# A change to a kernel

A Trainium2 kernel in Tile. Each change is traced through the code before it is run; then its result is given, and at the end why.

## The inputs

From the reference program:

~~~python
D_MODEL = 1024
BATCH = 1
SEQ = 256
DEPTH = 2
GRID_W = 64
CTX_LEN = 256
HEAD_DIM = 64
ROPE_THETA = 10000.0
A_HEADS = 8
A_KV_HEADS = 2
Q_BLOCK = 128
NA_HEADS = 8
NA_WIN_R = 8
NA_WIN_C = 16
ML_HEADS = 4
ML_HEAD_DIM = 128
ML_CHUNK = 64
N_BRANCH = 3
BRANCH_W = 512
N_GROUPS = 4
EXPERTS_PER_GROUP = 8
N_EXPERTS = N_GROUPS * EXPERTS_PER_GROUP
TOP_K = 2
D_EXPERT = 256
EPS = 1e-6
NEG_INF = -1e30
IN_SPLITS = (
    A_HEADS * HEAD_DIM, A_KV_HEADS * HEAD_DIM, A_KV_HEADS * HEAD_DIM,
    NA_HEADS * HEAD_DIM, NA_HEADS * HEAD_DIM, NA_HEADS * HEAD_DIM,
    ML_HEADS * ML_HEAD_DIM, ML_HEADS * ML_HEAD_DIM, ML_HEADS * ML_HEAD_DIM, ML_HEADS * ML_HEAD_DIM,
    2 * 2 * ML_HEADS,
    N_BRANCH * D_MODEL,
)
IN_WIDTH = sum(IN_SPLITS)
kernel_name = 'hybrid_gqa_natten_mlstm_hmoe_dit'
_drawn_inputs = setup_inputs
def setup_inputs(seed: int = 0) -> dict:
    key = jax.random.key(seed)
    ks = jax.random.split(key, 24)
    f32 = jnp.float32
    nrm = lambda k, shape, s: jax.random.normal(k, shape, f32) * s
    b_ml_i = nrm(ks[11], (DEPTH, 2, ML_HEADS), 0.1)
    b_ml_f = 3.0 + 3.0 * jax.random.uniform(ks[12], (DEPTH, 2, ML_HEADS), f32)
    return {
        'x': nrm(ks[0], (BATCH, SEQ, D_MODEL), 1.0),
        'c': nrm(ks[1], (BATCH, D_MODEL), 1.0),
        'ctx': nrm(ks[2], (BATCH, CTX_LEN, D_MODEL), 1.0),
        'c_ctx': nrm(ks[3], (D_MODEL,), 1.0),
        'w_mod': nrm(ks[4], (DEPTH, D_MODEL, 6 * D_MODEL), 0.5 * D_MODEL ** -0.5),
        'b_mod': nrm(ks[5], (DEPTH, 6 * D_MODEL), 0.02),
        'g_norm': 1.0 + nrm(ks[6], (DEPTH, 2, D_MODEL), 0.02),
        'w_in': nrm(ks[7], (DEPTH, D_MODEL, IN_WIDTH), D_MODEL ** -0.5),
        'b_merge': nrm(ks[8], (DEPTH, N_BRANCH, D_MODEL), 0.02),
        'g_qk': 1.0 + nrm(ks[9], (DEPTH, 4, HEAD_DIM), 0.02),
        'rpb': nrm(ks[10], (DEPTH, NA_HEADS, 2 * NA_WIN_R - 1, 2 * NA_WIN_C - 1), 0.1),
        'b_mlstm': jnp.stack([b_ml_i, b_ml_f], axis=2),
        'g_ml': 1.0 + nrm(ks[13], (DEPTH, ML_HEADS * ML_HEAD_DIM), 0.02),
        'w_branch': nrm(ks[14], (DEPTH, N_BRANCH, BRANCH_W, D_MODEL), BRANCH_W ** -0.5),
        'w_out': nrm(ks[15], (DEPTH, D_MODEL, D_MODEL), D_MODEL ** -0.5),
        'w_group': nrm(ks[16], (DEPTH, D_MODEL, N_GROUPS), D_MODEL ** -0.5),
        'b_group': nrm(ks[17], (DEPTH, N_GROUPS), 0.01),
        'w_router': nrm(ks[18], (DEPTH, D_MODEL, N_EXPERTS), D_MODEL ** -0.5),
        'b_router': nrm(ks[19], (DEPTH, N_EXPERTS), 0.01),
        'w_gate_up': nrm(ks[20], (DEPTH, N_EXPERTS, D_MODEL, 2 * D_EXPERT), D_MODEL ** -0.5),
        'w_down': nrm(ks[21], (DEPTH, N_EXPERTS, D_EXPERT, D_MODEL), D_EXPERT ** -0.5),
    }
def setup_inputs(seed=0):
    import zlib
    import numpy as np
    out = dict(_drawn_inputs(seed))
    spreads = {}
    factors = {'g_norm': 3.071,
     'b_merge': 8.0,
     'g_qk': 8.0,
     'rpb': 8.0,
     'g_ml': 8.0,
     'b_group': 8.0,
     'b_router': 7.69}
    for name, (base, spread) in spreads.items():
        noise = np.random.default_rng([zlib.crc32(name.encode()), seed]).standard_normal(out[name].shape)
        drawn = base * np.exp(spread * noise) if base else spread * noise
        out[name] = jnp.asarray(drawn.astype(out[name].dtype))
    for name, factor in factors.items():
        out[name] = (out[name] * factor).astype(out[name].dtype)
    return out
~~~

## The kernel

This version passes the check below. Parts that the changes do not touch are left out, as marked.

~~~python
from contextlib import ExitStack
import numpy as np
import concourse.bass as bass
import concourse.tile as tile
from concourse import mybir
from concourse._compat import with_exitstack
from concourse.masks import make_identity
F32 = mybir.dt.float32
F32R = mybir.dt.float32r
BF16 = mybir.dt.bfloat16
I32 = mybir.dt.int32
AF = mybir.ActivationFunctionType
ALU = mybir.AluOpType
AX = mybir.AxisListType
PSUM = bass.MemoryType.PSUM
DEPTH = 2
D = 1024
LAT = 256
CTX = 256
N = LAT + CTX
KT = D // 128
EPS = 1e-6
# ... lines 23 to 29 stand in the diff
    def __init__(self, tiles, per):
        self.tiles, self.per = tiles, per
    def __getitem__(self, k):
        return self.tiles[k // self.per][:, k % self.per]
@with_exitstack
def tile_backbone(ctx: ExitStack, tc: tile.TileContext, T, out):
    nc = tc.nc
    const = ctx.enter_context(tc.tile_pool(name="const", bufs=1))
    slab = ctx.enter_context(tc.tile_pool(name="slab", bufs=1))
    wp = ctx.enter_context(tc.tile_pool(name="wp", bufs=1))
    tp = ctx.enter_context(tc.tile_pool(name="tp", bufs=1))
    ps = ctx.enter_context(tc.tile_pool(name="ps", bufs=1, space=PSUM))
    cnt = [0]
# ... lines 43 to 49 stand in the diff
        t = slab.tile([128, 2048], dtype, tag=tag, name=nm(tag), bufs=SB[tag])
        v = t[:, :n]
        if len(shape) == 2:
            v = v.rearrange("p (a b) -> p a b", b=shape[1])
        elif len(shape) == 3:
            v = v.rearrange("p (a b c) -> p a b c", b=shape[1], c=shape[2])
        return v
    def t2(shape, dtype=F32, tag="t2", bufs=4):
        return tp.tile([128] + list(shape), dtype, tag=tag, name=nm(tag), bufs=bufs)
    def bank(tag, bufs):
        return ps.tile([128, 512], F32, tag=tag, name=nm(tag), bufs=bufs)
    def pmm():
        return bank("mm", 4)
    def pat():
        return bank("at", 2)
    def ptr():
        return bank("tr", 1)
    def transposed(dst, src, use=None):
        dst, src = (x if isinstance(x, list) else [x] for x in (dst, src))
# ... lines 69 to 78 left out
    def pao():
        return bank("ao", 1)
    def a2(shape, dtype=F32):
        return t2(shape, dtype, tag="a2", bufs=4)
    stream = ["p"]
    def small(shape, dtype=F32, tag=None, bufs=1):
        n = int(np.prod(shape))
        w = max(n, 8)
        if tag is None:
            if n <= 8:
                tag, bufs, w = "s1" + stream[0], (12 if stream[0] == "p" else 2), 8
            else:
                tag, bufs, w = "sm" + stream[0], (7 if stream[0] == "p" else 4), 32
        t = tp.tile([128, w], dtype, tag=tag, name=nm(tag), bufs=bufs)
        v = t[:, :n]
        if len(shape) == 2:
            v = v.rearrange("p (a b) -> p a b", b=shape[1])
        elif len(shape) == 3:
            v = v.rearrange("p (a b c) -> p a b c", b=shape[1], c=shape[2])
        return v
    ctile = {}
    def cst(name, shape, dtype=F32):
# ... lines 101 to 103 left out
    ident = cst("ident", [128])
# ... lines 105 to 107 left out
    def load(name, shape, src, eng=None):
        t = cst(name, shape)
        (eng or nc.gpsimd).dma_start(t, src)
        return t
# ... lines 112 to 114 left out
    X = [None]
    def load_x(src, tag, nt, eng=nc.scalar):
        X[0] = slabs(tag, nt)
        n = X[0].per
        for i, t in enumerate(X[0].tiles):
            eng.dma_start(t, src[:, n * i:n * i + n, :nt])
    bmerge = load("bmerge", [DEPTH, 3, KT], T["bmerge"])
    gml = load("gml", [DEPTH, 4], T["gml"])
    gqkT = load("gqkT", [DEPTH, 4], T["gqkT"])
    bml = load("bml", [DEPTH, 16], T["bml"].partition_broadcast(128))
    cmask = load("cmask", [64], T["cmask"])
    mmask = cst("mmask", [2, 2, 256], BF16)
    nc.gpsimd.dma_start(mmask, T["mmask"])
    tri = t2([4, 128], tag="t2")
# ... lines 129 to 135 stand in the diff
        out=before, in0=iota8.unsqueeze(1).to_broadcast([128, 8, 8]), in1=iota8.unsqueeze(2).to_broadcast([128, 8, 8]),
        op=ALU.is_lt)
    iota32 = load("iota32", [32], T["iota32"])
    iotap = load("iotap", [1], T["iotap"])
    id32 = cst("id32", [32], F32R)
    nc.vector.tensor_copy(id32, tri[:, 2, 0:32])
    tribs = cst("tribs", [128], BF16)
    nc.vector.tensor_copy(tribs, tri[:, 3])
    onesb = cst("onesb", [128], BF16)
    nc.vector.memset(onesb, 1.0)
    powm = cst("powm", [8])
    nc.vector.memset(powm, -0.5)
    hbm = cst("hbm", [DEPTH, 3, KT])
# ... lines 149 to 153 left out
    th = small([KT, 2])
    nc.scalar.activation(th, cT, AF.Tanh, bias=0.0, scale=0.5)
    c2 = small([KT, 2])
    nc.vector.scalar_tensor_tensor(c2, th, 1.0, cT, op0=ALU.add, op1=ALU.mult)
    nc.vector.tensor_scalar(cpad[:, 0:16].rearrange("p (k v) -> p k v", v=2), c2, 0.5, None, op0=ALU.mult)
    WB = 3
    def wraw(src, shape):
        t = wp.tile([128, 2048], F32, tag="wraw", name=nm("wraw"), bufs=WB)
        v = t[:, :shape[0] * shape[1]].rearrange("p (a b) -> p a b", b=shape[1])
        nc.sync.dma_start(v, src)
        return v
# ... lines 165 to 171 left out
        for src in pieces:
            hi = wp.tile([128, 1024], F32R, tag="whi", name=nm("whi"), bufs=3)
            lo = wp.tile([128, 1024], F32R, tag="wlo", name=nm("wlo"), bufs=3)
# ... lines 175 to 182 left out
    modT = [cst(f"modT{l}", [48, 2]) for l in range(DEPTH)]
# ... lines 184 to 187 left out
        for kk in range(2):
# ... lines 189 to 198 left out
        nc.vector.tensor_reduce(dst, view, axis=AX.X, op=ALU.add)
# ... lines 200 to 204 left out
        for _ in range(n):
            if len(mods) > stop:
                mod_chunk(*mods.pop(0), acc)
    class Stats:
        def __init__(self, nt, split=True):
# ... lines 210 to 224 left out
        def cols(self, p):
# ... lines 226 to 247 left out
    def norm_scale(l, which, ks):
        part = 0 if which == 0 else 3
# ... lines 250 to 256 left out
    def modulate(l, which, k, A, dst, xk, r, nt):
        part = 0 if which == 0 else 3
        xn = a2([512])
        (nc.gpsimd if k % 2 else nc.vector).tensor_tensor(out=xn[:, :nt], in0=xk[:, :nt], in1=r[:, :nt], op=ALU.mult)
        for v_ in range(nt // 256):
# ... lines 262 to 276 left out
    def slabs(tag, nq, dtype=F32):
        per = 2048 // nq
        return Slabs([s8(tag, [per, nq], dtype) for _ in range(KT // per)], per)
    def split_psum(hi, lo, p):
        nc.scalar.copy(hi, p)
        nc.vector.tensor_sub(lo, p, hi.bitcast(F32))
    def prep(src):
        return wsplit(wraw(src, [KT, 256]), [KT, 256])
    def mixers(l, need_ctx, xsrc, stats):
# ... lines 286 to 288 left out
        def scaled(ks, A=None):
# ... lines 290 to 296 left out
        def shifted(ks, A=None):
# ... lines 298 to 328 left out
        if l == 0:
# ... lines 330 to 342 left out
                nc.sync.dma_start(x.tiles[i // 2][:, 2 * (i % 2):2 * (i % 2) + 2], T["xT"][:, 2 * i:2 * i + 2])
            wm = {4: mod_w(4, "h")}
            w0 = wraw(win[12], [KT, 256])
# ... lines 346 to 399 left out
        def proj_t(src, ntt, wid=256):
# ... lines 401 to 417 left out
        def proj_f(src, nt, use, hh=hh, hl=hl):
# ... lines 419 to 461 left out
        def to_T(parts, H, dst, gain, lat_gain):
            for p in range(H // 2):
                q = pmm()
                for t in range(2 * len(parts)):
                    src = parts[t // 2][:, t % 2, 2 * p:2 * p + 2, :].rearrange("p h d -> p (h d)")
# ... lines 467 to 487 left out
        def attention(qT, kTv, vof, bias, yh, yl):
            def part(p, o, lat):
                k0, nkt = (0, 4) if lat else (2, 2)
                q0, nk = 128 * k0, 128 * nkt
                for qt in range(2):
                    PT = tp.tile([128, 2, 4, 128], F32, tag="PT", name=nm("PT"), bufs=PTB)
                    q = slice(q0 + 128 * qt, q0 + 128 * qt + 128)
                    S = [pat()[:, :nk] for _ in range(2)]
# ... lines 496 to 505 left out
                    if lat:
                        P = [a2([512]) for _ in range(2)]
                    else:
                        P = a2([512])
                        P = [P[:, 0:256], P[:, 256:512]]
# ... lines 511 to 542 left out
        def merge(br, yh, yl, G=None):
            for c in range(4):
                wb = wsplit(wraw(T["wbr"][l, br, c], [4, 256]), [4, 256])
                def branch(i, g):
                    f = 2 * c + i
                    bp = pmm()
                    cc = slice(128 * i, 128 * i + 128)
# ... lines 550 to 607 left out
        nc.scalar.activation(ab, ab, AF.Exp, bias=0.0, scale=-1.0)
        nc.scalar.activation(ab, ab, AF.Ln, bias=1.0, scale=1.0)
# ... lines 610 to 642 left out
        def gate_rows(h):
            nG[h] = tp.tile([128, 2, 512], F32, tag="PT", name=nm("nG"), bufs=PTB)
            for d in range(2):
                gp = pao()
# ... lines 647 to 655 left out
        def scan_tiles(h, lat):
# ... lines 657 to 659 left out
            W = s8(("y", "y", "mg")[unit[0] % 3], [2, 2, 512])
# ... lines 661 to 678 left out
            for j in range(2):
                t = tb + j
                S = pat() if lat else Sb[:, 256 * j:256 * j + 256]
# ... lines 682 to 694 left out
            for j in range(2):
                P = W[:, j, 0, :nk]
# ... lines 697 to 780 left out
        def bias(p, qt):
# ... lines 782 to 792 left out
        w0 = []
# ... lines 794 to 799 left out
        xT = X[0]
# ... lines 801 to 808 left out
        for c in range(4):
            wh, wl = wsplit(w0[c], [KT, 256]) if c < len(w0) else prep(T["wout"][l, c])
            for i in range(2):
                f = 2 * c + i
                p = pmm()
                cc = slice(128 * i, 128 * i + 128)
                for k in range(KT):
                    mm3(p[:, :nq], wh[k][:, cc], wl[k][:, cc], mh[k][:, :nq], ml[k][:, :nq], k == 0, k == KT - 1)
                for v_ in range(nq // 256):
                    s = slice(256 * v_, 256 * v_ + 256)
                    nc.vector.scalar_tensor_tensor(
                        xT[f][:, s], p[:, s], modT[l][:, 16 + f, v_:v_ + 1], xT[f][:, s], op0=ALU.mult, op1=ALU.add)
                st.step(xT[f])
                rt.step(xT[f], f)
# ... lines 823 to 867 stand in the diff
            mt = tp.tile([128, 4, 256], F32, tag="PT", name=nm("mt"), bufs=PTB).rearrange("p a b -> p (a b)")
            w = mt[:, 0:288].rearrange("p (k e) -> p k e", e=36)
            nc.gpsimd.dma_start(w, T["wr"][l])
            br = mt[:, 936:972]
            nc.gpsimd.dma_start(br, T["br"][l].partition_broadcast(128))
            self.lg = mt[:, 0:144].rearrange("p (t e) -> p t e", e=36)
            self.A = norm_scale(l, 1, slice(0, KT))
            self.c = mt[:, 864:936].rearrange("p (v e) -> p v e", e=36)
            self.wA = []
            cp = pat()
            for v_ in range(nt // 256):
                wa = mt[:, 288 * (v_ + 1):288 * (v_ + 2)].rearrange("p (k e) -> p k e", e=36)
                nc.vector.tensor_tensor(
                    out=wa, in0=w, in1=self.A[:, :, v_:v_ + 1].to_broadcast([128, KT, 36]), op=ALU.mult)
                self.wA.append(wa)
# ... lines 883 to 889 stand in the diff
            for t in range(ntt):
                nc.tensor.matmul(
                    self.ps[:, 36 * t:36 * t + 36], lhsT=xk[:, 128 * t:128 * t + 128], rhs=self.wA[t // 2][:, k],
                    start=(k == 0 and t == 0), stop=(k == KT - 1 and t == ntt - 1))
        def finish(self, st):
            ntt = self.nt // 128
            r = self.r = st.cols(self.ps[:, 256:256 + 2 * ntt])
            lg = self.lg[:, :ntt]
            nc.vector.tensor_tensor(
                out=lg, in0=self.ps[:, :36 * ntt].rearrange("p (t e) -> p t e", e=36),
                in1=r.unsqueeze(2).to_broadcast([128, ntt, 36]), op=ALU.mult)
            for v_ in range(self.nt // 256):
                c = slice(2 * v_, 2 * v_ + 2)
                nc.vector.tensor_tensor(
                    out=lg[:, c], in0=lg[:, c], in1=self.c[:, v_:v_ + 1].to_broadcast([128, 2, 36]), op=ALU.add)
            return self.lg
    def first_max(src, shape, iota_b, red_shape):
        mx = small(red_shape)
        nc.vector.tensor_reduce(mx, src, axis=AX.X, op=ALU.max)
        full = [128] + list(shape)
        eq = small(shape)
        nc.vector.tensor_tensor(out=eq, in0=src, in1=mx.unsqueeze(2).to_broadcast(full), op=ALU.is_equal)
        nc.vector.scalar_tensor_tensor(eq, eq, -64.0, iota_b, op0=ALU.mult, op1=ALU.add)
        ix = small(red_shape)
        nc.vector.tensor_reduce(ix, eq, axis=AX.X, op=ALU.min)
        nc.vector.tensor_tensor(out=eq, in0=eq, in1=ix.unsqueeze(2).to_broadcast(full), op=ALU.is_equal)
        return mx, eq
# ... lines 917 to 928 stand in the diff
        gmx, goh = first_max(lgg, [ntt, 4], iota4, [ntt])
        le = t2([512])[:, :ntt * 32].rearrange("p (t g e) -> p t g e", t=ntt, g=4)
        nc.vector.tensor_tensor(
            out=le, in0=lg[:, :ntt, 4:36].rearrange("p t (g e) -> p t g e", g=4),
            in1=goh.unsqueeze(3).to_broadcast([128, ntt, 4, 8]), op=ALU.mult)
        les = small([ntt, 8])
        nc.vector.tensor_reduce(les, le.rearrange("p t g e -> p t e g"), axis=AX.X, op=ALU.add)
        big = [128, ntt, 8, 8]
        lj, li = les.unsqueeze(2).to_broadcast(big), les.unsqueeze(3).to_broadcast(big)
        ge, gt = (t2([512])[:, :ntt * 64].rearrange("p (t i j) -> p t i j", t=ntt, i=8) for _ in range(2))
        nc.vector.tensor_tensor(out=ge, in0=lj, in1=li, op=ALU.is_ge)
        nc.vector.tensor_tensor(out=gt, in0=lj, in1=li, op=ALU.is_gt)
        nc.vector.tensor_tensor(
            out=ge, in0=ge, in1=before.unsqueeze(1).to_broadcast(big), op=ALU.mult)
        nc.vector.tensor_tensor(out=ge, in0=ge, in1=gt, op=ALU.max)
        place = small([ntt, 8])
        nc.vector.tensor_reduce(place, ge, axis=AX.X, op=ALU.add)
        oh = small([ntt, 8])
        nc.vector.tensor_scalar(oh, place, 2.0, None, op0=ALU.is_lt)
        sel = tp.tile([128, 4, 32], BF16, tag="sel", name=nm("sel"), bufs=1)
        gb = goh.unsqueeze(3).to_broadcast([128, ntt, 4, 8])
        nc.vector.tensor_tensor(
            out=sel[:, :ntt].rearrange("p t (g e) -> p t g e", g=4), in0=gb,
            in1=oh.unsqueeze(2).to_broadcast([128, ntt, 4, 8]), op=ALU.mult)
# ... lines 953 to 961 stand in the diff
        key = rw[:, :ntt, 64:96]
        nc.vector.scalar_tensor_tensor(key, sel[:, :ntt], 1024.0, rkv, op0=ALU.mult, op1=ALU.add)
        ge = small([ntt, 4])
        nc.vector.tensor_tensor(out=ge, in0=lgg, in1=gmx.unsqueeze(2).to_broadcast([128, ntt, 4]), op=ALU.subtract)
        nc.scalar.activation(ge, ge, AF.Exp)
        pg = small([ntt])
        nc.vector.tensor_reduce(pg, ge, axis=AX.X, op=ALU.add)
        m1 = small([ntt])
        nc.vector.tensor_reduce(m1, les, axis=AX.X, op=ALU.max)
        pe = small([ntt, 8])
        nc.vector.tensor_tensor(out=pe, in0=les, in1=m1.unsqueeze(2).to_broadcast([128, ntt, 8]), op=ALU.subtract)
# ... lines 973 to 975 left out
        nc.vector.tensor_reduce(den, pe, axis=AX.X, op=ALU.add)
# ... lines 977 to 990 left out
        rwT = tp.tile([128, 512], F32R, tag="ropet", name=nm("rwT"), bufs=1)
        nc.vector.tensor_copy(rwT[:96, :nt], tq[:96, :nt])
        mx = small([1])
        nc.vector.tensor_reduce(mx, key, axis=AX.XY, op=ALU.max)
# ... lines 995 to 1000 left out
        for i in range(ntt // 2):
            hth.append(s8("h", [2, D], F32R))
            htl.append(s8("h", [2, D], F32R))
        for g in range(4):
            hk = []
            for k in (2 * g, 2 * g + 1):
                hk.append(t2([512]))
                modulate(l, 1, k, rt.A[:, k], hk[-1], xT[k], r, nt)
            for i in range(ntt // 2):
                q = pmm()
                for j in range(2):
                    for n_ in range(2):
                        o = 256 * j + 128 * n_
                        nc.tensor.transpose(
# ... lines 1015 to 1163 stand in the diff
                w = s8("qkv", [KT, 256])
                nc.sync.dma_start(w, T["wmod"][mods[0]])
                mod_chunk(*mods.pop(0), pat, w)
        top = nc.values_load(mi[0:1, 0:1], min_val=0, max_val=2048,
                             skip_runtime_bounds_check_because="the key is 1024 + a rank below 512, or a rank")
        with tc.If(top >= 1024 + CAP):
            over = t2([512])[:, :ntt * 32].rearrange("p (t e) -> p t e", e=32)
            nc.vector.tensor_scalar(over, key, float(1024 + CAP), None, op0=ALU.is_ge)
            nc.vector.tensor_tensor(out=dw[:, :ntt], in0=dw[:, :ntt], in1=over, op=ALU.mult)
            ec = mt[:, 512:544]
            nc.vector.tensor_copy(ec, iota32)
            hT = Slabs([s8("mg", [4, N]) for _ in range(2)], 4)
            for t in range(ntt):
                for k in range(KT):
                    q = ptr()
                    c = slice(128 * k, 128 * k + 128)
# ... lines 1180 to 1224 stand in the diff
                    nxt[0].step(xT[f])
            else:
                for f in range(0, KT, 2):
                    emit(f)
        return nxt[0]
    st, rt = mixers(0, True, T["xT"], None)
    st = moe(0, N, st, rt)
    sp = ctx.enter_context(tc.tile_pool(name="spill", bufs=1, space=bass.MemoryType.DRAM))
    xs = sp.tile([128, KT, N], F32, name="xs")
    for i in range(2):
        nc.scalar.dma_start(xs[:, 4 * i:4 * i + 4], X[0].tiles[i])
    st, rt = mixers(1, False, xs, st)
    moe(1, LAT, st, rt)
def _pack(inputs):
    a = {k: np.asarray(v) for k, v in inputs.items()}
    P = 128
    def kmaj(w):
        return np.ascontiguousarray(w.reshape(w.shape[0] // P, P, w.shape[1]).transpose(1, 0, 2))
    T = {}
# ... lines 1244 to 1263 left out
    aq = np.concatenate([np.arange(64 * h, 64 * h + 64) for h in A_ORDER])
    cols = np.concatenate([
        np.arange(512, 768), aq, np.arange(1280, 2304), np.arange(768, 1280),
        np.arange(3328 + 256, 3840), np.arange(2304, 3328), np.arange(3840, 4352), np.arange(4368, 7440)])
    assert len(cols) == 28 * 256
    T["win"] = np.ascontiguousarray(
        w[:, :, cols].reshape(DEPTH, KT, P, 28, 256).transpose(0, 3, 2, 1, 4))
    pc = np.concatenate([np.arange(3328, 3328 + 256), np.arange(4352, 4368)])
    T["winp"] = np.ascontiguousarray(w[:, :, pc].reshape(DEPTH, KT, P, 272).transpose(0, 2, 1, 3))
    wb = a["w_branch"].copy()
    wb[:, 0] = a["w_branch"][:, 0][:, aq]
    T["wbr"] = np.ascontiguousarray(wb.reshape(DEPTH, 3, 4, P, 4, 256).transpose(0, 1, 4, 3, 2, 5))
    T["wout"] = np.ascontiguousarray(a["w_out"].reshape(DEPTH, KT, P, 4, 256).transpose(0, 3, 2, 1, 4))
    T["wr"] = np.ascontiguousarray(
# ... lines 1278 to 1286 stand in the diff
    C = {}
    t = np.arange(LAT)
    row, col = (t // 64).astype(np.float32), (t % 64).astype(np.float32)
    inv = np.float32(10000.0) ** (-np.arange(16, dtype=np.float32) / np.float32(16))
    ang = np.concatenate([row[:, None] * inv, col[:, None] * inv], axis=-1).astype(np.float32)
    cs = np.stack([np.cos(ang), np.sin(ang)], axis=1).astype(np.float32)
    C["rope"] = np.ascontiguousarray(cs.reshape(2, 128, 2, 32).transpose(1, 0, 2, 3))
    c = np.arange(64)
    st = np.clip(c - 8, 0, 48)
    ok = (c[None] >= st[:, None]) & (c[None] < st[:, None] + 16)
    cm = np.where(ok, 0.0, NEG).astype(np.float32)
    C["cmask"] = np.concatenate([cm, cm], axis=0)
    s = np.arange(256)
    mm = np.zeros((2, 2, 128, 256), np.float32)
    for qt in range(2):
        q = np.arange(128) + 128 * qt
        mm[qt, 0] = np.where(s[None] <= q[:, None], 0.0, -NEG)
        mm[qt, 1] = np.where(s[None] >= q[:, None], 0.0, -NEG)
    C["mmask"] = np.ascontiguousarray(mm.transpose(2, 0, 1, 3)).astype(mybir.dt.np(BF16))
    p = np.arange(128)
# ... lines 1307 to 1322 stand in the diff
    }
    out = nc.dram_tensor("out_x", (128, KT, LAT), F32, kind="ExternalOutput").ap()
    with tile.TileContext(nc, schedule_with_timeline_sim=True) as tc:
        tile_backbone(tc, T, out)
    r = run_bass_kernel_spmd(nc, [{"in_" + n: v for n, v in arrays.items()}], core_ids=[0])
    y = np.asarray(r.results[0]["out_x"])
    return np.ascontiguousarray(y.transpose(2, 1, 0).reshape(1, LAT, D))
~~~

## The check

Each version is built for the chip and then run in the instruction-level simulator with its race detector on. The run must end, and the outputs must be finite and agree with the reference within bounds. A version can fail by a data race, a semaphore race, a deadlock, NaN or inf, wrong values, a read of memory that it has not written, or a refusal by the build. The simulator fills memory that was never written with NaN and refuses most reads of bytes that still belong to an earlier tile. Tile gives a tile its slot at its first write; tiles of one tag take their slots in the order in which the code first writes them, while other ready work may be reordered; a deadlock over slots is found when the kernel is built.

## Change 1, to the kernel above

~~~diff
--- before.py
+++ after.py
@@ -23,7 +23,7 @@
 NEG = -1e30
 E_NUM = 32
 DE = 256
-CAP = 64
+CAP = 32
 PTB = 3
 A_ORDER = (0, 4, 1, 5, 2, 6, 3, 7)
 class Slabs:
@@ -43,7 +43,7 @@
     def nm(p):
         cnt[0] += 1
         return f"{p}_{cnt[0]}"
-    SB = {"h": 4, "mg": 2, "qkv": 6, "y": 2}
+    SB = {"h": 4, "mg": 2, "qkv": 6, "y": 3}
     def s8(tag, shape, dtype=F32):
         n = int(np.prod(shape))
         assert n <= 2048
@@ -129,7 +129,7 @@
     nc.gpsimd.dma_start(tri, T["tri"])
     trib = cst("trib", [2, 128], BF16)
     nc.vector.tensor_copy(trib, tri[:, 0:2])
-    iota64 = load("iota64", [64], T["iota64"])
+    iotas = load("iotas", [CAP], T["iotas"])
     iota8 = load("iota8", [8], T["iota8"])
     before = cst("before", [8, 8])
     nc.vector.tensor_tensor(
@@ -823,45 +823,36 @@
         start_fetch(l, nq)
         return st, rt
     fetched, slot_tags, lead = {}, [], []
-    last_pair = E_NUM // 2 - 1
+    NQ = E_NUM // 4
     def start_fetch(l, nt):
         if nt == N:
-            slot_tags[:] = ["qkv"] * 4 + ["mg"] * 2 + ["wraw"] * 3
+            slot_tags[:] = ["qkv"] * 4 + ["wraw"] * 3
+            fetch_up(l, 0, range(4))
         else:
             slot_tags[:] = ["qkv"] * 4 + ["mg", "y"] + ["qkv"] + ["h"] * 2 + ["wraw"] * 2 + ["mg", "wraw"] + ["whi", "wlo"] * 3
-        for hf in range(1 if nt == N else 2):
-            fetch_up(l, 0, (hf,))
-            fetch_up(l, 1, (hf,))
-        if nt != N:
+            fetch_up(l, 0)
+            fetch_up(l, 1)
             fetch_down(l, 0)
-    def fetch_slots(k, n):
+    def fetch_slot(src):
         def slot(k):
             tag = slot_tags.pop(0)
             if tag not in ("mg", "y"):
                 slot_tags.append(tag)
             if tag not in ("wraw", "whi", "wlo"):
-                return s8(tag, [k, n])
-            t = wp.tile([128, k * n], F32R if tag != "wraw" else F32, tag=tag, name=nm(tag), bufs=WB)
-            return (t.bitcast(F32) if tag != "wraw" else t).rearrange("p (a b) -> p a b", b=n)
+                return s8(tag, [k, 512])
+            t = wp.tile([128, k * 512], F32R if tag != "wraw" else F32, tag=tag, name=nm(tag), bufs=WB)
+            return (t.bitcast(F32) if tag != "wraw" else t).rearrange("p (a b) -> p a b", b=512)
         h = 2 if slot_tags[0] in ("whi", "wlo") else 1
-        return Slabs([slot(k // h) for _ in range(h)], k // h)
-    def fill(w, src, cols=slice(None)):
+        w = Slabs([slot(4 // h) for _ in range(h)], 4 // h)
         for i, t in enumerate(w.tiles):
-            nc.sync.dma_start(t[:, :, cols], src[:, w.per * i:w.per * i + w.per, cols])
-    def fetch_up(l, pr, hfs=(0, 1)):
-        if pr <= last_pair:
-            gu = fetched.setdefault(("up", pr), [[None, None], [None, None]])
-            for hf in hfs:
-                for e in range(2):
-                    gu[e][hf] = fetch_slots(4, 512)
-                    fill(gu[e][hf], T["wgu"][l, 2 * pr + e, :, 4 * hf:4 * hf + 4])
-    def fetch_down(l, pr):
-        if pr <= last_pair:
-            wd = fetched["down", pr] = [fetch_slots(2, D) for _ in range(2)]
-            halves = [slice(0, 512), slice(512, D)] if pr == last_pair else [slice(None)]
-            for cols in halves:
-                for e in range(2):
-                    fill(wd[e], T["wdn"][l, 2 * pr + e], cols)
+            nc.sync.dma_start(t, src[:, w.per * i:w.per * i + w.per])
+        return w
+    def fetch_up(l, q, ks=range(KT)):
+        if q < NQ:
+            fetched.setdefault(("up", q), []).extend(fetch_slot(T["wgu"][l, q, k]) for k in ks)
+    def fetch_down(l, q):
+        if q < NQ:
+            fetched["down", q] = [[fetch_slot(T["wdn"][l, q, cc, kk]) for kk in range(2)] for cc in range(2)]
     class Router:
         def __init__(self, l, nt):
             self.l, self.nt, self.ps = l, nt, pat()
@@ -883,7 +874,7 @@
                 for k in range(KT):
                     nc.tensor.matmul(
                         cp[:, 36 * v_:36 * v_ + 36], lhsT=modT[l][:, 24 + k, v_:v_ + 1].to_broadcast([128, 128]),
-                        rhs=w[:, k], start=(k == 0), stop=(k == KT - 1))
+                        rhs=w[:, k], start=(k == 0), stop=True)
                 nc.vector.tensor_tensor(out=self.c[:, v_], in0=cp[:, 36 * v_:36 * v_ + 36], in1=br, op=ALU.add)
         def step(self, xk, k):
             ntt = self.nt // 128
@@ -917,12 +908,12 @@
     def moe(l, nt, st, rt):
         xT = X[0]
         ntt = nt // 128
-        npair = E_NUM // 2
+        ns = nt // 256
         lg = rt.finish(st)
         if l == 0:
             mod_fill(5)
-            fetch_up(l, 0, (1,))
-            fetch_up(l, 1, (1,))
+            fetch_up(l, 0, range(4, KT))
+            fetch_up(l, 1)
             fetch_down(l, 0)
         iota4 = iota8[:, 0:4].unsqueeze(1).to_broadcast([128, ntt, 4])
         lgg = lg[:, :ntt, 0:4]
@@ -953,9 +944,9 @@
         rk = pat()
         rkv = rk[:, :ntt * 32].rearrange("p (t e) -> p t e", e=32)
         for t in range(ntt):
-            for j in range(t + 1):
+            for j in range(2 * (t // 2), t + 1):
                 nc.tensor.matmul(
-                    rkv[:, t], lhsT=(tribs if j == t else onesb), rhs=sel[:, j], start=(j == 0), stop=(j == t))
+                    rkv[:, t], lhsT=(tribs if j == t else onesb), rhs=sel[:, j], start=(j % 2 == 0), stop=(j == t))
         mt = tp.tile([128, 4, 256], F32, tag="PT", name=nm("mt"), bufs=PTB).rearrange("p a b -> p (a b)")
         rw = mt[:, 0:384].rearrange("p (t e) -> p t e", e=96)
         dw = mt[:, 384:512].rearrange("p (t e) -> p t e", e=32)
@@ -1015,149 +1006,148 @@
                             q[:, o:o + 128], hk[n_][:, 256 * i + 128 * j:256 * i + 128 * j + 128], ident)
                 c = slice(256 * g, 256 * g + 256)
                 split_psum(hth[i][:, :, c], htl[i][:, :, c], q.rearrange("p (j c) -> p j c", j=2))
-        ys = {}
-        Cs = {}
+        ys, Cs, ths = {}, {}, {}
         nxt = [None]
-        def combine(pairs):
-            if l == 0 and pairs[-1] == npair - 1:
+        def combine(q):
+            if l == 0 and q == NQ - 1:
                 nxt[0] = Stats(nt, False)
             for f in range(KT):
                 p = pmm()
-                n_ = 0
-                for pr in pairs:
+                for v_ in range(ns):
+                    c = slice(256 * v_, 256 * v_ + 256)
                     for part in range(2):
                         nc.tensor.matmul(
-                            p[:, :nt], lhsT=ys[pr][:, part, 128 * f:128 * f + 128], rhs=Cs[pr][:, :nt],
-                            start=(n_ == 0), stop=(n_ == 2 * len(pairs) - 1))
-                        n_ += 1
-                for v_ in range(nt // 256):
+                            p[:, c], lhsT=ys[q, v_][:, part, 128 * f:128 * f + 128], rhs=Cs[q][:, c],
+                            start=(part == 0), stop=(part == 1))
+                for v_ in range(ns):
                     c = slice(256 * v_, 256 * v_ + 256)
                     nc.vector.scalar_tensor_tensor(
                         xT[f][:, c], p[:, c], modT[l][:, 40 + f, v_:v_ + 1], xT[f][:, c], op0=ALU.mult, op1=ALU.add)
                 if nxt[0] is not None:
                     nxt[0].step(xT[f])
-                if l == DEPTH - 1 and pairs[-1] == npair - 1 and f % 2 == 1:
+                if l == DEPTH - 1 and q == NQ - 1 and f % 2 == 1:
                     emit(f - 1)
         def emit(f):
             nc.sync.dma_start(out[:, f:f + 2], xT.tiles[0][:, f:f + 2])
-        def one_hots(q):
+        def one_hots(o):
             if nt == N:
                 t_ = wp.tile([128, 1024], F32R, tag="whi", name=nm("whi"), bufs=3)
             else:
                 t_ = tp.tile([128, 1024], F32R, tag="PT", name=nm("S"), bufs=PTB)
-            S = t_[:, :256 * ntt].rearrange("p (t e s) -> p t e s", t=ntt, e=4)
+            S = t_[:, :256 * ntt].rearrange("p (t e s) -> p t e s", t=ntt, e=8)
             for j in range(ntt):
                 nc.vector.tensor_tensor(
-                    out=S[:, j], in0=rw[:, j, 64 + 4 * q:68 + 4 * q].unsqueeze(2).to_broadcast([128, 4, 64]),
-                    in1=iota64.unsqueeze(1).to_broadcast([128, 4, 64]), op=ALU.is_equal)
-            return t_[:, :256 * ntt].rearrange("p (t n) -> p t n", t=ntt)
-        def gather(S, xe, k2):
+                    out=S[:, j], in0=rw[:, j, 64 + 8 * o:72 + 8 * o].unsqueeze(2).to_broadcast([128, 8, CAP]),
+                    in1=iotas.unsqueeze(1).to_broadcast([128, 8, CAP]), op=ALU.is_equal)
+            return t_[:, :256 * ntt].rearrange("p (v t n) -> p v t n", t=2, n=256)
+        def gather(S, v_, xe, k2):
             p = pmm()
             for k in (2 * k2, 2 * k2 + 1):
-                for t in range(ntt):
+                for t in range(2):
                     for part, ht in enumerate((hth, htl)):
                         nc.tensor.matmul(
                             p[:, 256 * (k % 2):256 * (k % 2) + 256],
-                            lhsT=ht[t // 2][:, t % 2, 128 * k:128 * k + 128], rhs=S[:, t],
-                            start=(t == 0 and part == 0), stop=(t == ntt - 1 and part == 1))
+                            lhsT=ht[v_][:, t, 128 * k:128 * k + 128], rhs=S[:, v_, t],
+                            start=(t == 0 and part == 0), stop=(t == 1 and part == 1))
             nc.scalar.copy(xe[:, 2 * k2:2 * k2 + 2], p.rearrange("p (k n) -> p k n", k=2))
         whs = tp.tile([128, 16], F32, tag="whs", name=nm("whs"), bufs=1)
         def scatter_mats(q):
-            sx = t2([4, 64], F32R)
-            nc.vector.tensor_copy(sx[:96], id32[:96, 4 * q:4 * q + 4].unsqueeze(2).to_broadcast([96, 4, 64]))
+            sx = t2([4, CAP], F32R)
+            nc.vector.tensor_copy(sx[:96], id32[:96, 4 * q:4 * q + 4].unsqueeze(2).to_broadcast([96, 4, CAP]))
             sx = sx.rearrange("p e s -> p (e s)")
             if nt == N:
-                ct = wp.tile([128, 1024], F32R, tag="wlo", name=nm("wlo"), bufs=3)
+                C = wp.tile([128, 1024], F32R, tag="wlo", name=nm("wlo"), bufs=3)
             else:
-                ct = t2([512], F32R)
-            for pi in range(2):
-                pr = 2 * q + pi
-                C = ct[:, nt * pi:nt * pi + nt]
-                Cs[pr] = C
-                kb = pao()
-                nc.tensor.matmul(
-                    kb[:, :nt], lhsT=sx[64:96, 128 * pi:128 * pi + 128], rhs=rwT[64:96, :nt], start=True, stop=True)
-                nc.vector.tensor_scalar(C[:, :nt], kb[:, :nt], iotap, None, op0=ALU.is_equal)
-                wbk = pao()
-                nc.tensor.matmul(
-                    wbk[:, :nt], lhsT=sx[0:64, 128 * pi:128 * pi + 128], rhs=rwT[0:64, :nt], start=True, stop=True)
-                junk = t2([512])
+                C = t2([512], F32R)
+            Cs[q] = C
+            kb = pao()
+            nc.tensor.matmul(kb[:, :nt], lhsT=sx[64:96], rhs=rwT[64:96, :nt], start=True, stop=True)
+            nc.vector.tensor_scalar(C[:, :nt], kb[:, :nt], iotap, None, op0=ALU.is_equal)
+            wbk = pao()
+            nc.tensor.matmul(wbk[:, :nt], lhsT=sx[0:64], rhs=rwT[0:64, :nt], start=True, stop=True)
+            junk = t2([512])
+            for v_ in range(ns):
+                c = slice(256 * v_, 256 * v_ + 256)
                 nc.vector.tensor_tensor_reduce(
-                    junk[:, :nt], wbk[:, :nt], C[:, :nt].bitcast(F32), 0.5, 0.0, ALU.mult, ALU.add, whs[:, pr:pr + 1])
-        def gate_up(pr, xe, gp, ks=range(KT)):
-            gu = fetched["up", pr]
+                    junk[:, c], wbk[:, c], C[:, c].bitcast(F32), 0.5, 0.0, ALU.mult, ALU.add,
+                    whs[:, 2 * q + v_:2 * q + v_ + 1])
+        def gate_up(q, xe, gps, ks=range(KT)):
             for k in ks:
-                for e in range(2):
-                    s0 = 128 * (pr % 2) + 64 * e
-                    nc.tensor.matmul(
-                        gp[64 * e:64 * e + 64], lhsT=xe[:, k, s0:s0 + 64], rhs=gu[e][k // 4][k % 4],
-                        start=(k == 0), stop=(k == KT - 1))
-        def swiglu(pr, gp):
+                w = fetched["up", q][k]
+                for v_ in range(ns):
+                    for e in range(4):
+                        s0 = 128 * (q % 2) + CAP * e
+                        nc.tensor.matmul(
+                            gps[v_][CAP * e:CAP * e + CAP], lhsT=xe[v_][:, k, s0:s0 + CAP], rhs=w[e],
+                            start=(k == 0), stop=True)
+        def swiglu(q, v_, gp):
             th = a2([512])
             nc.scalar.activation(th[:, 0:256], gp[:, 0:256], AF.Tanh, bias=0.0, scale=0.5)
             nc.vector.scalar_tensor_tensor(
                 th[:, 0:256], th[:, 0:256], 1.0, gp[:, 0:256], op0=ALU.add, op1=ALU.mult)
             nc.vector.scalar_tensor_tensor(
-                th[:, 256:512], th[:, 0:256], whs[:, pr:pr + 1], gp[:, 256:512], op0=ALU.mult, op1=ALU.mult)
-            return th
-        def act_T(th):
-            q = ptr()
-            for i in range(2):
-                nc.tensor.transpose(q[:, 128 * i:128 * i + 128], th[:, 256 + 128 * i:384 + 128 * i], ident)
-            aT = t2([2, 256], tag="kva", bufs=2)[:, :, 0:128]
-            nc.scalar.copy(aT, q[:, 0:256].rearrange("p (a b) -> p a b", a=2))
+                th[:, 256:512], th[:, 0:256], whs[:, 2 * q + v_:2 * q + v_ + 1], gp[:, 256:512],
+                op0=ALU.mult, op1=ALU.mult)
+            ths[q, v_] = th
+        def act_T(q):
+            p = ptr()
+            for v_ in range(ns):
+                for i in range(2):
+                    c = 256 * v_ + 128 * i
+                    nc.tensor.transpose(p[:, c:c + 128], ths[q, v_][:, 256 + 128 * i:384 + 128 * i], ident)
+            aT = t2([ns, 2, 128], tag="kva", bufs=2)
+            nc.scalar.copy(aT, p[:, 0:nt].rearrange("p (v a b) -> p v a b", v=ns, a=2))
             return aT
-        def down(pr, aT):
-            wd = fetched.pop(("down", pr))
-            y = s8("mg", [2, D], F32R)
-            ys[pr] = y
+        def down(q, aT):
+            wd = fetched.pop(("down", q))
+            for v_ in range(ns):
+                ys[q, v_] = s8("mg", [2, D], F32R)
             for cc in range(2):
-                yp = pmm()
-                for kk in range(2):
-                    for e in range(2):
-                        nc.tensor.matmul(
-                            yp[64 * e:64 * e + 64], lhsT=aT[:, kk, 64 * e:64 * e + 64],
-                            rhs=wd[e][kk][:, 512 * cc:512 * cc + 512], start=(kk == 0), stop=(kk == 1))
                 c = slice(512 * cc, 512 * cc + 512)
-                split_psum(y[:, 0, c], y[:, 1, c], yp)
-            if pr % 2 == 1:
-                combine([pr - 1, pr])
-        def ahead(pr):
-            fetch_up(l, pr + 2)
-            fetch_down(l, pr + 1)
+                for v_ in range(ns):
+                    yp = pmm()
+                    for kk in range(2):
+                        for e in range(4):
+                            nc.tensor.matmul(
+                                yp[CAP * e:CAP * e + CAP], lhsT=aT[:, v_, kk, CAP * e:CAP * e + CAP],
+                                rhs=wd[cc][kk][e], start=(kk == 0), stop=(kk == 1))
+                    split_psum(ys[q, v_][:, 0, c], ys[q, v_][:, 1, c], yp)
         S = one_hots(0)
-        xe = s8("y", [KT, 256])
+        xe = [s8("y", [KT, 256]) for _ in range(ns)]
         scatter_mats(0)
-        gps = [pat(), pat()]
+        gps = [pat() for _ in range(ns)]
         for hf in range(2):
             for k2 in (2 * hf, 2 * hf + 1):
-                gather(S, xe, k2)
-            for pr in range(2):
-                gate_up(pr, xe, gps[pr], range(4 * hf, 4 * hf + 4))
-        pend = None
-        for q in range(8):
-            if q < 7:
-                S = one_hots(q + 1)
-                xe_next = s8("y", [KT, 256])
+                for v_ in range(ns):
+                    gather(S, v_, xe[v_], k2)
+            gate_up(0, xe, gps, range(4 * hf, 4 * hf + 4))
+        for q in range(NQ):
+            o = q // 2
+            if q % 2 == 0 and o < 3:
+                S = one_hots(o + 1)
+                xe_next = []
             if q > 0:
-                scatter_mats(q)
-            for pi in range(2):
-                pr = 2 * q + pi
-                if pend is not None:
-                    aT = act_T(pend[1])
-                ahead(pr)
-                gp = gps[pi] if q == 0 else pat()
-                if q > 0:
-                    gate_up(pr, xe, gp)
-                th = swiglu(pr, gp)
-                if pend is not None:
-                    down(pend[0], aT)
-                pend = pr, th
-                if q < 7:
-                    gather(S, xe_next, 2 * pi)
-                    gather(S, xe_next, 2 * pi + 1)
-            xe = xe_next
-        down(pend[0], act_T(pend[1]))
+                aT = act_T(q - 1)
+                gps = [pat() for _ in range(ns)]
+                gate_up(q, xe, gps)
+            for v_ in range(ns):
+                swiglu(q, v_, gps[v_])
+            fetch_up(l, q + 2)
+            fetch_down(l, q + 1)
+            if q > 0:
+                down(q - 1, aT)
+                combine(q - 1)
+            if q + 1 < NQ:
+                scatter_mats(q + 1)
+            if o < 3:
+                if ns == 2 or q % 2 == 0:
+                    xe_next.append(s8("y", [KT, 256]))
+                for k2 in range(4) if ns == 2 else (2 * (q % 2), 2 * (q % 2) + 1):
+                    gather(S, len(xe_next) - 1, xe_next[-1], k2)
+                if q % 2 == 1:
+                    xe = xe_next
+        down(NQ - 1, act_T(NQ - 1))
+        combine(NQ - 1)
         if l == 0:
             lead.append((prep(T["win"][1, 12]), norm_scale(1, 0, slice(0, KT))))
             for _ in range(5):
@@ -1180,45 +1170,47 @@
                     nc.tensor.matmul(q[:, :128], lhsT=hth[t // 2][:, t % 2, c].bitcast(F32), rhs=ident, start=True, stop=False)
                     nc.tensor.matmul(q[:, :128], lhsT=htl[t // 2][:, t % 2, c].bitcast(F32), rhs=ident, start=False, stop=True)
                     nc.vector.tensor_copy(hT[k][:, 128 * t:128 * t + 128], q[:, :128])
-            with tc.For_i(0, E_NUM, 1) as e:
-                g0 = wraw(T["wgu"][l, bass.ds(e, 1), :, 0:4].rearrange("o p k n -> (o p) k n"), [4, 512])
-                g1 = wraw(T["wgu"][l, bass.ds(e, 1), :, 4:8].rearrange("o p k n -> (o p) k n"), [4, 512])
-                w0 = wraw(T["wdn"][l, bass.ds(e, 1)].rearrange("o p k n -> (o p) k n"), [2, 1024])
-                wq = small([32])
-                nc.vector.tensor_scalar(wq, ec, 0.0, 0.5, op0=ALU.is_equal, op1=ALU.mult)
-                nc.vector.tensor_scalar(ec, ec, -1.0, None, op0=ALU.add)
-                pickd = t2([512])[:, :ntt * 32].rearrange("p (t e) -> p t e", e=32)
-                nc.vector.tensor_tensor(
-                    out=pickd, in0=dw[:, :ntt], in1=wq.unsqueeze(1).to_broadcast([128, ntt, 32]), op=ALU.mult)
-                wt = small([ntt])
-                nc.vector.tensor_reduce(wt, pickd, axis=AX.X, op=ALU.add)
-                aT = s8("y", [2, 512])
-                for t in range(ntt):
-                    gp = pat()
-                    for k in range(KT):
-                        nc.tensor.matmul(
-                            gp, lhsT=hT[k][:, 128 * t:128 * t + 128], rhs=(g0, g1)[k // 4][:, k % 4],
-                            start=(k == 0), stop=(k == KT - 1))
-                    th = t2([512])
-                    nc.scalar.activation(th[:, 0:256], gp[:, 0:256], AF.Tanh, bias=0.0, scale=0.5)
-                    nc.vector.scalar_tensor_tensor(
-                        th[:, 0:256], th[:, 0:256], 1.0, gp[:, 0:256], op0=ALU.add, op1=ALU.mult)
-                    nc.vector.scalar_tensor_tensor(
-                        th[:, 256:512], th[:, 0:256], wt[:, t:t + 1], gp[:, 256:512], op0=ALU.mult, op1=ALU.mult)
-                    q = ptr()
-                    for i in range(2):
-                        nc.tensor.transpose(q[:, 128 * i:128 * i + 128], th[:, 256 + 128 * i:384 + 128 * i], ident)
-                    nc.scalar.copy(aT[:, :, 128 * t:128 * t + 128], q[:, 0:256].rearrange("p (a b) -> p a b", a=2))
-                for f in range(KT):
-                    p = pmm()
-                    for kk in range(2):
-                        nc.tensor.matmul(
-                            p[:, :nt], lhsT=w0[:, kk, 128 * f:128 * f + 128], rhs=aT[:, kk, :nt],
-                            start=(kk == 0), stop=(kk == 1))
-                    for v_ in range(nt // 256):
-                        c = slice(256 * v_, 256 * v_ + 256)
+            with tc.For_i(0, NQ, 1) as q4:
+                for e in range(4):
+                    g0, g1 = (wraw(
+                        T["wgu"][l, bass.ds(q4, 1), 4 * hf:4 * hf + 4, :, e].rearrange("o k p n -> p (o k) n"), [4, 512])
+                        for hf in range(2))
+                    w0 = wraw(T["wdn"][l, bass.ds(q4, 1), :, :, :, e].rearrange("o c k p n -> p (o c k) n"), [4, 512])
+                    wq = small([32])
+                    nc.vector.tensor_scalar(wq, ec, 0.0, 0.5, op0=ALU.is_equal, op1=ALU.mult)
+                    nc.vector.tensor_scalar(ec, ec, -1.0, None, op0=ALU.add)
+                    pickd = t2([512])[:, :ntt * 32].rearrange("p (t e) -> p t e", e=32)
+                    nc.vector.tensor_tensor(
+                        out=pickd, in0=dw[:, :ntt], in1=wq.unsqueeze(1).to_broadcast([128, ntt, 32]), op=ALU.mult)
+                    wt = small([ntt])
+                    nc.vector.tensor_reduce(wt, pickd, axis=AX.X, op=ALU.add)
+                    aT = s8("y", [2, 512])
+                    for t in range(ntt):
+                        gp = pat()
+                        for k in range(KT):
+                            nc.tensor.matmul(
+                                gp, lhsT=hT[k][:, 128 * t:128 * t + 128], rhs=(g0, g1)[k // 4][:, k % 4],
+                                start=(k == 0), stop=True)
+                        th = t2([512])
+                        nc.scalar.activation(th[:, 0:256], gp[:, 0:256], AF.Tanh, bias=0.0, scale=0.5)
                         nc.vector.scalar_tensor_tensor(
-                            xT[f][:, c], p[:, c], modT[l][:, 40 + f, v_:v_ + 1], xT[f][:, c], op0=ALU.mult, op1=ALU.add)
+                            th[:, 0:256], th[:, 0:256], 1.0, gp[:, 0:256], op0=ALU.add, op1=ALU.mult)
+                        nc.vector.scalar_tensor_tensor(
+                            th[:, 256:512], th[:, 0:256], wt[:, t:t + 1], gp[:, 256:512], op0=ALU.mult, op1=ALU.mult)
+                        q = ptr()
+                        for i in range(2):
+                            nc.tensor.transpose(q[:, 128 * i:128 * i + 128], th[:, 256 + 128 * i:384 + 128 * i], ident)
+                        nc.scalar.copy(aT[:, :, 128 * t:128 * t + 128], q[:, 0:256].rearrange("p (a b) -> p a b", a=2))
+                    for f in range(KT):
+                        p = pmm()
+                        for kk in range(2):
+                            nc.tensor.matmul(
+                                p[:, :nt], lhsT=w0[:, 2 * (f // 4) + kk, 128 * (f % 4):128 * (f % 4) + 128], rhs=aT[:, kk, :nt],
+                                start=(kk == 0), stop=(kk == 1))
+                        for v_ in range(nt // 256):
+                            c = slice(256 * v_, 256 * v_ + 256)
+                            nc.vector.scalar_tensor_tensor(
+                                xT[f][:, c], p[:, c], modT[l][:, 40 + f, v_:v_ + 1], xT[f][:, c], op0=ALU.mult, op1=ALU.add)
             if nxt[0] is not None:
                 nxt[0].n = 0
                 for f in range(KT):
@@ -1278,9 +1270,9 @@
         np.concatenate([a["w_group"], a["w_router"]], axis=2).reshape(DEPTH, KT, P, 36).transpose(0, 2, 1, 3))
     T["br"] = np.ascontiguousarray(np.concatenate([a["b_group"], a["b_router"]], axis=1))
     T["wgu"] = np.ascontiguousarray(
-        a["w_gate_up"].reshape(DEPTH, E_NUM, KT, P, 512).transpose(0, 1, 3, 2, 4))
+        a["w_gate_up"].reshape(DEPTH, 8, 4, KT, P, 512).transpose(0, 1, 3, 4, 2, 5))
     T["wdn"] = np.ascontiguousarray(
-        a["w_down"].reshape(DEPTH, E_NUM, 2, P, D).transpose(0, 1, 3, 2, 4))
+        a["w_down"].reshape(DEPTH, 8, 4, 2, P, 2, 512).transpose(0, 1, 5, 3, 4, 2, 6))
     T.update(_constants())
     return T
 def _constants():
@@ -1307,16 +1299,16 @@
     C["tri"] = np.ascontiguousarray(np.stack(
         [(p[:, None] <= p[None]), (p[:, None] >= p[None]), (p[:, None] % 32 == p[None]), (p[:, None] < p[None])],
         axis=1).astype(np.float32))
-    C["iota64"] = np.tile(np.arange(64, dtype=np.float32) + 1024, (128, 1))
+    C["iotas"] = np.tile(np.arange(CAP, dtype=np.float32) + 1024, (128, 1))
     C["iota32"] = np.tile(np.arange(32, dtype=np.float32), (128, 1))
     C["iota8"] = np.tile(np.arange(8, dtype=np.float32), (128, 1))
-    C["iotap"] = (np.arange(128) % 64 + 1024).astype(np.float32).reshape(128, 1)
+    C["iotap"] = (np.arange(128) % CAP + 1024).astype(np.float32).reshape(128, 1)
     return C
 def kernel(**inputs):
     import concourse.bacc as bacc
     from concourse.bass_utils import run_bass_kernel_spmd
     arrays = _pack(inputs)
-    nc = bacc.Bacc("TRN2", target_bir_lowering=False, num_devices=1)
+    nc = bacc.Bacc("TRN2", target_bir_lowering=False, num_devices=1, dynamic_dma_scratch_size=4096)
     T = {
         n: nc.dram_tensor("in_" + n, v.shape, mybir.dt.from_np(v.dtype), kind="ExternalInput").ap()
         for n, v in arrays.items()
~~~

### Trace

**Step 1, hunks in order.**
- `CAP` 64→32.
- `SB["y"]` 2→3: one more 8 KiB slot.
- `iota64`→`iotas` `[CAP]`.
- Fetching: quads of four experts, `NQ = 8`. `fetch_slot` makes one `[4,512]` tile per call, or a whi/wlo pair of half that size each. `fetch_up` extends a list in `fetched`. `fetch_down` stores a 2×2 list. `start_fetch` has a new order, and layer 0 drops its two `mg`.
- Router `stop=True`.
- `moe`: `ns`, and layer 0's remaining fetches.
- Rank matmuls restart every two token tiles.
- Expert loop: `one_hots`, `gather`, `scatter_mats`, `gate_up`, `swiglu`, `act_T`, `down`, `combine`. Tags include y, mg, whi, wlo, PT, t2, kva, a2; banks mm, at, tr, ao.
- Overflow loop over `NQ` with four experts inside.
- `_pack` layouts of `wgu` and `wdn`; constants; DMA scratch size 4096.

**Step 2, ranks.** For t=0..3, j runs {0}, {0,1}, {2}, {2,3}, with `start=(j % 2 == 0)` and `stop=(j == t)`. Each `rkv[:, t]` is opened and finished before the next opens. A later start clears the bits of the bank but not the data, as the Trainium skill's PSUM page says, so finished columns survive. Ranks now count inside 256 tokens. That agrees with `Cs[q][:, c]` being used per `v_`, and with overflow tested at `1024 + CAP`.

**Step 3, layouts.** `wgu` becomes (2, 8, 8, 128, 4, 512), so `T["wgu"][l, q, k]` is [128,4,512] and fits the tile. `wdn` becomes (2, 8, 2, 2, 128, 4, 512), so `[l, q, cc, kk]` is also [128,4,512]. `w[e]` passes through `Slabs` with per 4, or per 2 for a whi/wlo pair: e=3 gives tile 1, column 1. In the overflow loop `w0` index `2 * (f // 4) + kk` matches (c k). Its rearrange merges a size-1 `o` with a sliced `k`. Whether the builder accepts that is not printed.

**Step 4, quadrants.** Do four experts in one bank clear one another? `gps[v_][CAP * e:CAP * e + CAP]` is partitions 0-31, 32-63, 64-95 and 96-127, one quadrant each. A start clears bank × written quadrants only, so at k=0 the four starts are disjoint, and k=1..7 add. `yp` likewise. The tensor engine page lists output starts 0/32/64/96, so the operand position is legal. `combine` and `gather` run their two column groups one after the other.

**Step 5, scatter and gating.** `sx` is 4×32 = 128 columns, so `kb` is [128, nt]. `iotap` is p%32+1024, which matches slot s of expert e at partition 32e+s. `whs` column `2 * q + v_` reaches 15 of 16. `tensor_tensor_reduce` takes one PSUM input. `iotas` is loaded with the same `CAP` width in `_constants`. These close.

**Step 6, working slots inside one layer.** Layer 0, tag y (3): `xe` takes two, q=0 appends a third. At q=1 the fourth is first written after `gate_up(1)`, the last reader of the first two. At q=2 and q=3 the same pattern repeats, and the last octet adds none. Tag mg (2): `down(q-1)` takes both, and `combine(q-1)` reads both before the next `down`. Tag at (2): `gps` of q waits for `swiglu` of q-1, which is earlier. Tag a2 (4): two `ths` per quad are read by `act_T` of the next trip. wlo (3): two `Cs` are live at most. No cycle arises here.

**Step 7, weight slots in layer 0 taken alone.** The list is qkv×4, wraw×3, rotating. up 0 makes eight tiles, up 1 eight, down 0 four. qkv has 6 slots and wraw 3, so nine tiles can be held. Tile ten, up 1's second, waits for an early up 0 tile, whose reader is `gate_up(0, ...)`. Does any other reader exist? This turns on who else looks up `fetched["up", 0]`.

**Step 8, lifetime of the dictionary.** `fetched, slot_tags, lead = {}, [], []` stands once in the backbone, outside `moe`. The writer is `fetched.setdefault(("up", q), []).extend(...)`, keyed by q and not by l. The reader is `w = fetched["up", q][k]`, with k in 0..7. `down` has `fetched.pop(("down", q))`, but no printed line pops or clears an "up" entry: `start_fetch` only refills `slot_tags`. The removed code also used setdefault, but then stored `gu[e][hf] = fetch_slots(4, 512)` over the old handles, so layer 1 replaced them. The new code appends.

By hand: after layer 0, `fetched["up", 0]` has eight tiles (range(4) plus range(4, KT)). Layer 1's `start_fetch` calls `fetch_up(1, 0)`: the list exists, and grows to 16. `gate_up(0, ...)` in layer 1 reads indices 0..7, which are layer 0's tiles. Indices 8..15 are never read. The middle trip, q=4, and the last, q=7, do the same.

**Step 9, consequence.** Would this give stale data, or merely wrong weights? Tile's release for a tile depends on all its accessors, and layer 1's `gate_up` matmuls are now accessors of all 64 up tiles of layer 0. None of those can be released before layer 1's matmuls. Step 7's closing reader is therefore not the last reader. Layer 0's up 0 and up 1 want 16 tiles at once on at most nine slots, so the tenth fetch waits for a release that follows layer 1's `gate_up(0)`. That matmul needs layer 1's `xe`, which comes through layer 0's `combine`, which needs the `gate_up(1)` weights that the tenth and later fetches would bring. The cycle closes on every schedule. Stale data would need the slots to be recycled under live readers, which this release rule does not permit.

**Step 10, remaining places.** Layer 1's 20 initial fetches use the 16 first slots, then qkv four times. The later ones would wait for `gate_up(0)`, and `mg` and `y` are popped once each per entry, so that list alone would run. Router `stop=True` changes no bits, since `last_mm` has no observable effect. One doubt remains: an omitted line might empty `fetched`, though nothing printed suggests it.

**Step 11, weighing.** The certain fault is the "up" list that survives layer 0. It pins layer 0's weight tiles until layer 1 and exhausts qkv and wraw while layer 0 is still fetching. Wrong layer-0 weights in layer 1 would come second, and the unseen rearrange merge is only possible. The expectation is a slot deadlock found when the kernel is built.

Verdict before the run: it deadlocks (chance of passing: 4 in 100).

### Result

The version deadlocked.

~~~text
DeadlockException: Deadlock detected!
Tile qkv_1072_6087 (needed by I-6088, InstDMACopy from kernel.py::848) is waiting for a slot of tag 'qkv' of pool 'slab' (bufs=6); all of that tag's slots are held by qkv_1002_5610, qkv_1003_5611, qkv_1048_5972, qkv_1049_5974, qkv_1050_5976, qkv_1051_5978.
Tile wraw_1076_6095 (needed by I-6096, InstDMACopy from kernel.py::848) is waiting for a slot of tag 'wraw' of pool 'wp' (bufs=3); all of that tag's slots are held by wraw_1069_6081, wraw_1070_6083, wraw_1071_6085.
Tile ao_1260_7018 (needed by I-7019, InstMatmult from kernel.py::1067) is waiting for a slot of tag 'ao' of pool 'ps' (bufs=1); all of that tag's slots are held by ao_1259_7015.
Tile wlo_1258_7014 (needed by I-7017, InstTensorScalarPtr from kernel.py::1065) is waiting for a slot of tag 'wlo' of pool 'wp' (bufs=3); all of that tag's slots are held by wlo_1143_6297, wlo_1173_6491, wlo_1215_6750.
If the tiles on a line above must be live at the same time, raise bufs= for their tag or give some of them another tag.
  line 1317, in kernel: with tile.TileContext(nc, schedule_with_timeline_sim=True) as tc:
~~~

## Trying a fix

Steps 8 and 9 found it: qkv_1048 to 1051 are layer 0's first four up-0 tiles, wraw_1069 to 1071 the next three. qkv_1072 is already the eighth tile, since qkv_1002 and 1003 hold two slots; ao_1260 and wlo_1258 wait downstream. The dictionary needs emptying between layers.

~~~diff
--- before.py
+++ after.py
@@ -826,4 +826,5 @@
     NQ = E_NUM // 4
     def start_fetch(l, nt):
+        fetched.clear()
         if nt == N:
             slot_tags[:] = ["qkv"] * 4 + ["wraw"] * 3
~~~

Layer 1 now reads its own eight tiles per quad, so the last reader of each layer 0 up tile is its own gate_up. The seven free weight slots then recycle in the order of use: up 0, up 1, down 0, up 2, down 1. Layer 1's list holds five qkv, two h, three wraw and three pairs that rotate, which also fits. The overflow path, the values and the smaller DMA scratch were never run, and remain the risk. Chance of passing: 80 in 100.

The patched version stopped with an error in the simulator.

~~~text
RuntimeError: I-5644: start=False matmul into at_1011_5641 outside an open accumulation group in that PSUM bank (none started, already stopped, or the data belongs to another group): missing start=True?
~~~

### A second try, on top of the first

The first cause held: the deadlock is gone and a fault it hid shows. I-5644 is a start=False matmul into at_1011_5641, a bank of `pat()`. The number lies just after the loads I-5610 and I-5611 and before layer 0's first fetches at 5972, where `Router.__init__` takes `cp = pat()`; that is likely the bank. The change made its stop `stop=True`, so the k=0 matmul closes the group and k=1 adds outside one. The chip ignores the stop flag, but the check tracks it. The same slip stands in `gate_up` and in the overflow loop's `gp` matmuls. All three need `stop=(k == KT - 1)`, the condition each had before. The rank, gather, `down` and `combine` matmuls close only at their last addition.

~~~diff
--- before.py
+++ after.py
@@ -876,5 +876,5 @@
                     nc.tensor.matmul(
                         cp[:, 36 * v_:36 * v_ + 36], lhsT=modT[l][:, 24 + k, v_:v_ + 1].to_broadcast([128, 128]),
-                        rhs=w[:, k], start=(k == 0), stop=True)
+                        rhs=w[:, k], start=(k == 0), stop=(k == KT - 1))
                 nc.vector.tensor_tensor(out=self.c[:, v_], in0=cp[:, 36 * v_:36 * v_ + 36], in1=br, op=ALU.add)
         def step(self, xk, k):
@@ -1081,5 +1081,5 @@
                         nc.tensor.matmul(
                             gps[v_][CAP * e:CAP * e + CAP], lhsT=xe[v_][:, k, s0:s0 + CAP], rhs=w[e],
-                            start=(k == 0), stop=True)
+                            start=(k == 0), stop=(k == KT - 1))
         def swiglu(q, v_, gp):
             th = a2([512])
@@ -1192,5 +1192,5 @@
                             nc.tensor.matmul(
                                 gp, lhsT=hT[k][:, 128 * t:128 * t + 128], rhs=(g0, g1)[k // 4][:, k % 4],
-                                start=(k == 0), stop=True)
+                                start=(k == 0), stop=(k == KT - 1))
                         th = t2([512])
                         nc.scalar.activation(th[:, 0:256], gp[:, 0:256], AF.Tanh, bias=0.0, scale=0.5)
~~~

Each group now stays open from k=0 to k=7, so every start=False matmul finds it open. In `gate_up` four groups share a bank on separate quadrants, as two did before on 64 partitions each, and `down` already leaves four open. Slots and data flow are unchanged. The expert loop and overflow path have not yet run in the simulator, so wrong values or a further refusal remain possible, though the recounted layouts agree. Chance of passing: 82 in 100.

The patched version passed the check.

The run confirms that clearing `fetched` ends the deadlock. The `stop` edits only satisfy the check's open-group rule; the sums stay the same. `Router` is likely where the refusal arose; no run tested the other two sites alone. Nothing of the change is lost except `stop=True`. "the loads I-5610 and I-5611" is false: those numbers are suffixes of tile names, and calling them loads guessed at left-out lines. The patched version was not run on a chip.

## Why change 1 failed

By the description of Tile, a tile's release depends on all of its accessors. A lookup that returns an old handle therefore adds a reader, and here that reader needs the result of the layer that is short of slots. Before the change `gu[e][hf] = fetch_slots(4, 512)` replaced each old handle, so layer 1 read its own tiles and added no reader to layer 0's.

The second rule belongs to the check, as its message states: here, in this kernel, a `start=False` matmul needs an accumulation group still open in its bank. The condition `stop=(k == KT - 1)` kept it open before the change. On the chip, by the Trainium skill's PSUM page, the flag that ends a group has no observable effect.

On a chip. The build stops while the instructions are being ordered, so no program exists and nothing reaches a chip.

The trace in hindsight. The forecast was right, and by the real cause. Step 8 decided it by following the dictionary's lifetime across layers, and step 9 turned that into the slot cycle. A count in steps 7 and 9 is false. Step 7 allows nine weight tiles and makes the tenth the first to wait, and step 9 repeats it. Two of the six `qkv` slots were held by older tiles, so seven tiles fit and the eighth, the last of up 0, waited.

The trace did not foresee the second fault. Step 10 says of the router's `stop=True` that it changes no bits. That is true of the chip, but the check tracks the end of a group and refuses the next `start=False` matmul. The same flag in `gate_up` and in the overflow loop was not weighed.

Step 3 left the `(o k)` rearrange open and step 11 called it possible; the patched version keeps those lines, so the builder accepts them. The doubt about an omitted line emptying `fetched` is settled as well, since the deadlock was gone once `fetched.clear()` was added. The wrong weights that step 11 put second are the same fault, and the patched version lacks them.

To carry over. When a handle store that outlives a layer changes from overwriting to appending, check what the next layer's lookup returns: an old handle gives the old tile a late reader and holds its slot. A flag that the chip ignores may still be tracked by the check, so read it against the check's rule too.
